# HGRN2 scan stage: the masked level blocks are summed on VectorE before a single output matmul per chunk

A Trainium2 kernel in raw Bass, reviewed for correctness before it was run.

## The reference

~~~python
import math
import jax, jax.numpy as jnp
from jax import lax
import numpy as np
D_MODEL = 1024
BATCH = 1
SEQ = 512
DEPTH = 2
GRID_W = 64
CTX_LEN = 256
EPS = 1e-6
ROPE_THETA = 10000.0
Q_BLOCK = 128
MIX_HALF = D_MODEL // 2
HEAD_DIM = 64
GQA_Q_HEADS = MIX_HALF // HEAD_DIM
GQA_KV_HEADS = GQA_Q_HEADS // 4
GQA_IN = (GQA_Q_HEADS + 2 * GQA_KV_HEADS) * HEAD_DIM
HG_DK = 128
HG_DV = 128
HG_HEADS = MIX_HALF // HG_DV
HG_W = HG_HEADS * HG_DK
HG_IN = 5 * HG_W
GLA_CHUNK = 64
MLA_HEADS = MIX_HALF // HEAD_DIM
MLA_NOPE = 64
MLA_ROPE = 32
MLA_V = 64
MLA_Q_RANK = 384
MLA_KV_RANK = 256
MLA_IN = MLA_Q_RANK + MLA_KV_RANK + MLA_ROPE
S5_WIDTH = MIX_HALF
S5_GROUP = 16
S5_GROUPS = S5_WIDTH // S5_GROUP
S5_STATE = 64
EVEN_IN = GQA_IN + HG_IN
ODD_IN = MLA_IN + S5_WIDTH
MIX_OUT = 2 * MIX_HALF
PEER_HEADS = 8
PEER_KEYS = 128
N_EXPERTS = PEER_KEYS * PEER_KEYS
PEER_TOPK = 16
PEER_QDIM = 256
PEER_HALF = PEER_QDIM // 2
PEER_BLOCK = 128
N_EVEN = (DEPTH + 1) // 2
N_ODD = DEPTH // 2
kernel_name = 'hybrid_gqa_hgrn2_mla_s5_peer_dit'
def _rms_norm(x, g):
    xf = x.astype(jnp.float32)
    y = xf * lax.rsqrt(jnp.mean(xf * xf, axis=-1, keepdims=True) + EPS)
    return (y * g.astype(jnp.float32)).astype(x.dtype)
def _modulate(h, shift, scale):
    return h * (1.0 + scale) + shift
def _axial_angles(rows, rot_dim):
    axis_dim = rot_dim // 2
    inv = ROPE_THETA ** (-jnp.arange(0, axis_dim, 2, dtype=jnp.float32) / axis_dim)
    t = jnp.arange(rows * GRID_W)
    r = (t // GRID_W).astype(jnp.float32)
    col = (t % GRID_W).astype(jnp.float32)
    return r[:, None] * inv, col[:, None] * inv
def _rope_1d(x, ang):
    cos = jnp.cos(ang)[:, None, :]
    sin = jnp.sin(ang)[:, None, :]
    x1, x2 = jnp.split(x.astype(jnp.float32), 2, axis=-1)
    return jnp.concatenate([x1 * cos - x2 * sin, x1 * sin + x2 * cos], axis=-1).astype(x.dtype)
def _rope_2d(x, angs):
    xr, xc = jnp.split(x, 2, axis=-1)
    return jnp.concatenate([_rope_1d(xr, angs[0]), _rope_1d(xc, angs[1])], axis=-1)
def _attend(q, k, v):
    b, hk, g, t, dq = q.shape
    nb = t // Q_BLOCK
    qb = jnp.moveaxis(q.reshape(b, hk, g, nb, Q_BLOCK, dq), 3, 0)
    scale = dq ** -0.5
    def block(qi):
        s = jnp.einsum('bhgqd,bhkd->bhgqk', qi, k).astype(jnp.float32) * scale
        p = jax.nn.softmax(s, axis=-1).astype(v.dtype)
        return jnp.einsum('bhgqk,bhkd->bhgqd', p, v)
    o = lax.map(block, qb)
    return jnp.moveaxis(o, 0, 3).reshape(b, hk, g, t, v.shape[-1])
def _merge_heads(o):
    return o.transpose(0, 3, 1, 2, 4).reshape(o.shape[0], o.shape[3], -1)
def _gqa(pa, pc, qn_g, kn_g, angs, need_ctx):
    nq = GQA_Q_HEADS * HEAD_DIM
    nk = GQA_KV_HEADS * HEAD_DIM
    grp = GQA_Q_HEADS // GQA_KV_HEADS
    def parts(p):
        b_, t_ = p.shape[0], p.shape[1]
        q = _rms_norm(p[..., :nq].reshape(b_, t_, GQA_Q_HEADS, HEAD_DIM), qn_g)
        k = _rms_norm(p[..., nq:nq + nk].reshape(b_, t_, GQA_KV_HEADS, HEAD_DIM), kn_g)
        v = p[..., nq + nk:].reshape(b_, t_, GQA_KV_HEADS, HEAD_DIM)
        return q, k, v
    def qh(a):
        return a.reshape(a.shape[0], a.shape[1], GQA_KV_HEADS, grp, HEAD_DIM).transpose(0, 2, 3, 1, 4)
    def kh(a):
        return a.transpose(0, 2, 1, 3)
    q, k, v = parts(pa)
    qc, kc, vc = parts(pc)
    q = _rope_2d(q, angs)
    k = _rope_2d(k, angs)
    k_all = jnp.concatenate([kh(kc), kh(k)], axis=2)
    v_all = jnp.concatenate([kh(vc), kh(v)], axis=2)
    y = _merge_heads(_attend(qh(q), k_all, v_all))
    yc = _merge_heads(_attend(qh(qc), kh(kc), kh(vc))) if need_ctx else None
    return y, yc
def _gla_scan(q, k, v, logf, s0):
    q, k, v, logf = (a.astype(jnp.float32) for a in (q, k, v, logf))
    b, h, t, dk = q.shape
    n = t // GLA_CHUNK
    def chunks(a):
        return jnp.moveaxis(a.reshape(b, h, n, GLA_CHUNK, a.shape[-1]), 2, 0)
    lower = jnp.tril(jnp.ones((GLA_CHUNK, GLA_CHUNK), dtype=bool))[:, :, None]
    def step(state, blk):
        qc, kc, vc, lc = blk
        cum = jnp.cumsum(lc, axis=2)
        rel = cum[:, :, :, None, :] - cum[:, :, None, :, :]
        dec = jnp.exp(jnp.where(lower, rel, -jnp.inf))
        att = jnp.einsum('bhtc,bhtsc,bhsc->bhts', qc, dec, kc)
        out = (jnp.einsum('bhts,bhsv->bhtv', att, vc)
               + jnp.einsum('bhtc,bhcv->bhtv', qc * jnp.exp(cum), state))
        last = cum[:, :, -1:, :]
        state = (jnp.exp(last[:, :, 0, :, None]) * state
                 + jnp.einsum('bhsc,bhsv->bhcv', kc * jnp.exp(last - cum), vc))
        return state, out
    s_final, o = lax.scan(step, s0, (chunks(q), chunks(k), chunks(v), chunks(logf)))
    return jnp.moveaxis(o, 0, 2).reshape(b, h, t, v.shape[-1]), s_final
def _hgrn2(pa, pc, lb, onorm_g, need_ctx):
    def heads(a):
        return a.reshape(a.shape[0], a.shape[1], HG_HEADS, -1).transpose(0, 2, 1, 3)
    def parts(p):
        q = heads(p[..., :HG_W])
        fs = (heads(p[..., HG_W:2 * HG_W]), heads(p[..., 2 * HG_W:3 * HG_W]))
        i = heads(p[..., 3 * HG_W:4 * HG_W])
        g = p[..., 4 * HG_W:]
        return q, fs, i, g
    def gate(fraw, lbd):
        lbd = lbd[None, :, None, :]
        f = lbd + (1.0 - lbd) * jax.nn.sigmoid(fraw.astype(jnp.float32))
        return 1.0 - f, jnp.log(f)
    q, fs, i, g = parts(pa)
    qc, fcs, ic, gc = parts(pc)
    s_zero = jnp.zeros((pa.shape[0], HG_HEADS, HG_DK, HG_DV), jnp.float32)
    o = 0.0
    oc = 0.0
    for d in range(2):
        fl = (lambda a: jnp.flip(a, axis=2)) if d == 1 else (lambda a: a)
        kc_, lc_ = gate(fcs[d], lb[d])
        k_, l_ = gate(fs[d], lb[d])
        o_ctx, s_ctx = _gla_scan(fl(qc), fl(kc_), fl(ic), fl(lc_), s_zero)
        o_lat, _ = _gla_scan(fl(q), fl(k_), fl(i), fl(l_), s_ctx)
        o = o + fl(o_lat)
        if need_ctx:
            oc = oc + fl(o_ctx)
    def readout(o_, g_):
        o_ = _rms_norm(o_, onorm_g).transpose(0, 2, 1, 3)
        return o_.reshape(o_.shape[0], o_.shape[1], -1) * jax.nn.silu(g_)
    return readout(o, g), (readout(oc, gc) if need_ctx else None)
def _mla(pa, pc, qa_g, w_qup, kva_g, w_kvup, angs, need_ctx):
    r0 = MLA_Q_RANK
    r1 = MLA_Q_RANK + MLA_KV_RANK
    def parts(p, rotate):
        b_, t_ = p.shape[0], p.shape[1]
        q = (_rms_norm(p[..., :r0], qa_g) @ w_qup).reshape(b_, t_, MLA_HEADS, MLA_NOPE + MLA_ROPE)
        kv = (_rms_norm(p[..., r0:r1], kva_g) @ w_kvup).reshape(b_, t_, MLA_HEADS, MLA_NOPE + MLA_V)
        q_nope, q_rope = q[..., :MLA_NOPE], q[..., MLA_NOPE:]
        k_rope = p[..., r1:][:, :, None, :]
        if rotate:
            q_rope = _rope_2d(q_rope, angs)
            k_rope = _rope_2d(k_rope, angs)
        q = jnp.concatenate([q_nope, q_rope], axis=-1)
        k = jnp.concatenate([kv[..., :MLA_NOPE],
                             jnp.broadcast_to(k_rope, (b_, t_, MLA_HEADS, MLA_ROPE))], axis=-1)
        v = kv[..., MLA_NOPE:]
        return q.transpose(0, 2, 1, 3)[:, :, None], k.transpose(0, 2, 1, 3), v.transpose(0, 2, 1, 3)
    q, k, v = parts(pa, True)
    qc, kc, vc = parts(pc, False)
    k_all = jnp.concatenate([kc, k], axis=2)
    v_all = jnp.concatenate([vc, v], axis=2)
    y = _merge_heads(_attend(q, k_all, v_all))
    yc = _merge_heads(_attend(qc, kc, vc)) if need_ctx else None
    return y, yc
def _diag_scan(abar, bu, h0):
    bu = jnp.moveaxis(bu, 1, 0)
    if h0 is not None:
        bu = bu.at[0].add(abar * h0)
    a = jnp.broadcast_to(abar, (bu.shape[0], 1) + abar.shape)
    def combine(l, r):
        return l[0] * r[0], r[0] * l[1] + r[1]
    _, h = lax.associative_scan(combine, (a, bu))
    return jnp.moveaxis(h, 0, 1)
def _s5(ua, uc, a_re, a_im, log_dt, b_re, b_im, c_re, c_im, d_skip, w_glu, b_glu, need_ctx):
    f32 = jnp.float32
    def grp(u):
        return u.astype(f32).reshape(u.shape[0], u.shape[1], S5_GROUPS, S5_GROUP)
    u = grp(ua)
    ucg = grp(uc)
    dsk = d_skip.astype(f32).reshape(S5_GROUPS, S5_GROUP)
    y = dsk * u
    yc = dsk * ucg if need_ctx else None
    for d in range(2):
        fl = (lambda a: jnp.flip(a, axis=1)) if d == 1 else (lambda a: a)
        lam = lax.complex(a_re[d].astype(f32), a_im[d].astype(f32))
        dt = jnp.exp(log_dt[d].astype(f32))[:, None]
        abar = jnp.exp(lam * dt)
        bbar = ((abar - 1.0) / lam)[..., None] * lax.complex(b_re[d].astype(f32), b_im[d].astype(f32))
        cmat = lax.complex(c_re[d].astype(f32), c_im[d].astype(f32))
        h_ctx = _diag_scan(abar, jnp.einsum('btgc,gpc->btgp', fl(ucg), bbar), None)
        h_lat = _diag_scan(abar, jnp.einsum('btgc,gpc->btgp', fl(u), bbar), h_ctx[:, -1])
        y = y + fl(jnp.einsum('gcp,btgp->btgc', cmat, h_lat).real)
        if need_ctx:
            yc = yc + fl(jnp.einsum('gcp,btgp->btgc', cmat, h_ctx).real)
    def glu(y_):
        z = jax.nn.gelu(y_.reshape(y_.shape[0], y_.shape[1], S5_WIDTH), approximate=False)
        return z * jax.nn.sigmoid(z @ w_glu + b_glu)
    return glu(y), (glu(yc) if need_ctx else None)
def _peer(h, wq, keys, u_tab, v_tab):
    shp = h.shape
    blocks = h.reshape(-1, PEER_BLOCK, shp[-1])
    def block(hb):
        n = hb.shape[0]
        q = (hb @ wq).reshape(n, PEER_HEADS, 2, PEER_HALF)
        s = jnp.einsum('thpk,hpnk->thpn', q, keys).astype(jnp.float32)
        s1, i1 = lax.top_k(s[:, :, 0], PEER_TOPK)
        s2, i2 = lax.top_k(s[:, :, 1], PEER_TOPK)
        cand = (s1[..., :, None] + s2[..., None, :]).reshape(n, PEER_HEADS, PEER_TOPK * PEER_TOPK)
        cidx = (i1[..., :, None] * PEER_KEYS + i2[..., None, :]).reshape(n, PEER_HEADS, PEER_TOPK * PEER_TOPK)
        sc, pos = lax.top_k(cand, PEER_TOPK)
        eidx = jnp.take_along_axis(cidx, pos, axis=-1)
        gw = jax.nn.softmax(sc, axis=-1)
        a = jnp.einsum('thkd,td->thk', u_tab[eidx], hb)
        w = (jax.nn.gelu(a.astype(jnp.float32), approximate=False) * gw).astype(hb.dtype)
        return jnp.einsum('thk,thkd->td', w, v_tab[eidx])
    return lax.map(block, blocks).reshape(shp)
def setup_inputs(seed: int = 0) -> dict:
    key = jax.random.key(seed)
    ks = iter(jax.random.split(key, 48))
    f32 = jnp.float32
    def nrm(shape, scale):
        return jax.random.normal(next(ks), shape, f32) * scale
    def gain(shape):
        return 1.0 + 0.02 * jax.random.normal(next(ks), shape, f32)
    d = D_MODEL
    a_im = (jnp.pi * jnp.arange(S5_STATE, dtype=f32)
            + 0.01 * jax.random.normal(next(ks), (N_ODD, 2, S5_GROUPS, S5_STATE), f32))
    return {
        'x': nrm((BATCH, SEQ, d), 1.0),
        'c': nrm((BATCH, d), 1.0),
        'ctx': nrm((BATCH, CTX_LEN, d), 1.0),
        'c_ctx': nrm((d,), 1.0),
        'ada_w': nrm((DEPTH, d, 6 * d), d ** -0.5),
        'ada_b': nrm((DEPTH, 6 * d), 0.02),
        'norm1_g': gain((DEPTH, d)),
        'norm2_g': gain((DEPTH, d)),
        'ev_w_in': nrm((N_EVEN, d, EVEN_IN), d ** -0.5),
        'ev_w_out': nrm((N_EVEN, MIX_OUT, d), MIX_OUT ** -0.5),
        'gqa_qn_g': gain((N_EVEN, HEAD_DIM)),
        'gqa_kn_g': gain((N_EVEN, HEAD_DIM)),
        'hg_lb_logits': nrm((2, N_EVEN + 1, HG_W), 0.5),
        'hg_onorm_g': gain((N_EVEN, HG_DV)),
        'od_w_in': nrm((N_ODD, d, ODD_IN), d ** -0.5),
        'od_w_out': nrm((N_ODD, MIX_OUT, d), MIX_OUT ** -0.5),
        'mla_qa_g': gain((N_ODD, MLA_Q_RANK)),
        'mla_w_qup': nrm((N_ODD, MLA_Q_RANK, MLA_HEADS * (MLA_NOPE + MLA_ROPE)), MLA_Q_RANK ** -0.5),
        'mla_kva_g': gain((N_ODD, MLA_KV_RANK)),
        'mla_w_kvup': nrm((N_ODD, MLA_KV_RANK, MLA_HEADS * (MLA_NOPE + MLA_V)), MLA_KV_RANK ** -0.5),
        's5_a_re': -0.5 + nrm((N_ODD, 2, S5_GROUPS, S5_STATE), 0.01),
        's5_a_im': a_im,
        's5_log_dt': jax.random.uniform(next(ks), (N_ODD, 2, S5_GROUPS), f32,
                                        minval=math.log(1e-3), maxval=math.log(1e-1)),
        's5_b_re': nrm((N_ODD, 2, S5_GROUPS, S5_STATE, S5_GROUP), (2 * S5_GROUP) ** -0.5),
        's5_b_im': nrm((N_ODD, 2, S5_GROUPS, S5_STATE, S5_GROUP), (2 * S5_GROUP) ** -0.5),
        's5_c_re': nrm((N_ODD, 2, S5_GROUPS, S5_GROUP, S5_STATE), S5_STATE ** -0.5),
        's5_c_im': nrm((N_ODD, 2, S5_GROUPS, S5_GROUP, S5_STATE), S5_STATE ** -0.5),
        's5_d': nrm((N_ODD, S5_WIDTH), 1.0),
        's5_w_glu': nrm((N_ODD, S5_WIDTH, S5_WIDTH), S5_WIDTH ** -0.5),
        's5_b_glu': nrm((N_ODD, S5_WIDTH), 0.02),
        'peer_wq': nrm((DEPTH, d, PEER_HEADS * PEER_QDIM), d ** -0.5),
        'peer_keys': nrm((DEPTH, PEER_HEADS, 2, PEER_KEYS, PEER_HALF), PEER_HALF ** -0.5),
        'peer_u': nrm((DEPTH, N_EXPERTS, d), d ** -0.5),
        'peer_v': nrm((DEPTH, N_EXPERTS, d), PEER_HEADS ** -0.5),
        'final_g': gain((d,)),
    }
def reference(x, c, ctx, c_ctx, ada_w, ada_b, norm1_g, norm2_g, ev_w_in, ev_w_out, gqa_qn_g, gqa_kn_g,
              hg_lb_logits, hg_onorm_g, od_w_in, od_w_out, mla_qa_g, mla_w_qup, mla_kva_g, mla_w_kvup,
              s5_a_re, s5_a_im, s5_log_dt, s5_b_re, s5_b_im, s5_c_re, s5_c_im, s5_d, s5_w_glu, s5_b_glu,
              peer_wq, peer_keys, peer_u, peer_v, final_g):
    rows = x.shape[1] // GRID_W
    angs_gqa = _axial_angles(rows, HEAD_DIM)
    angs_mla = _axial_angles(rows, MLA_ROPE)
    lb_all = jnp.cumsum(jax.nn.softmax(hg_lb_logits.astype(jnp.float32), axis=1), axis=1)
    s_c = jax.nn.silu(c)
    s_ctx = jax.nn.silu(c_ctx)
    xc = ctx
    for layer in range(DEPTH):
        need_ctx = layer < DEPTH - 1
        j = layer // 2
        mod = jnp.split((s_c @ ada_w[layer] + ada_b[layer])[:, None, :], 6, axis=-1)
        modc = jnp.split(s_ctx @ ada_w[layer] + ada_b[layer], 6, axis=-1)
        h = _modulate(_rms_norm(x, norm1_g[layer]), mod[0], mod[1])
        hc = _modulate(_rms_norm(xc, norm1_g[layer]), modc[0], modc[1])
        if layer % 2 == 0:
            pa = h @ ev_w_in[j]
            pc = hc @ ev_w_in[j]
            ya, yac = _gqa(pa[..., :GQA_IN], pc[..., :GQA_IN], gqa_qn_g[j], gqa_kn_g[j], angs_gqa, need_ctx)
            yb, ybc = _hgrn2(pa[..., GQA_IN:], pc[..., GQA_IN:],
                             lb_all[:, j].reshape(2, HG_HEADS, HG_DK), hg_onorm_g[j], need_ctx)
            w_out = ev_w_out[j]
        else:
            pa = h @ od_w_in[j]
            pc = hc @ od_w_in[j]
            ya, yac = _mla(pa[..., :MLA_IN], pc[..., :MLA_IN], mla_qa_g[j], mla_w_qup[j],
                           mla_kva_g[j], mla_w_kvup[j], angs_mla, need_ctx)
            yb, ybc = _s5(pa[..., MLA_IN:], pc[..., MLA_IN:], s5_a_re[j], s5_a_im[j], s5_log_dt[j],
                          s5_b_re[j], s5_b_im[j], s5_c_re[j], s5_c_im[j], s5_d[j], s5_w_glu[j],
                          s5_b_glu[j], need_ctx)
            w_out = od_w_out[j]
        x = x + mod[2] * (jnp.concatenate([ya, yb], axis=-1) @ w_out)
        if need_ctx:
            xc = xc + modc[2] * (jnp.concatenate([yac, ybc], axis=-1) @ w_out)
        h = _modulate(_rms_norm(x, norm2_g[layer]), mod[3], mod[4])
        x = x + mod[5] * _peer(h, peer_wq[layer], peer_keys[layer], peer_u[layer], peer_v[layer])
        if need_ctx:
            hc = _modulate(_rms_norm(xc, norm2_g[layer]), modc[3], modc[4])
            xc = xc + modc[5] * _peer(hc, peer_wq[layer], peer_keys[layer], peer_u[layer], peer_v[layer])
    return _rms_norm(x, final_g)
_drawn_inputs = setup_inputs
def setup_inputs(seed=0):
    import zlib
    import numpy as np
    out = dict(_drawn_inputs(seed))
    spreads = {}
    factors = {'gqa_qn_g': 7.35,
     'gqa_kn_g': 8.0,
     'hg_onorm_g': 2.966,
     'mla_qa_g': 8.0,
     'mla_kva_g': 6.332,
     's5_a_re': 200.0,
     's5_b_glu': 64.0,
     'final_g': 24.065,
     's5_a_im': 64.0,
     's5_log_dt': 64.0,
     's5_b_re': 64.0,
     's5_b_im': 64.0,
     's5_c_re': 64.0,
     's5_c_im': 64.0}
    for name, (base, spread) in spreads.items():
        noise = np.random.default_rng([zlib.crc32(name.encode()), seed]).standard_normal(out[name].shape)
        drawn = base * np.exp(spread * noise) if base else spread * noise
        out[name] = __import__('jax').numpy.asarray(drawn.astype(out[name].dtype))
    for name, factor in factors.items():
        out[name] = (out[name] * factor).astype(out[name].dtype)
    return out
~~~

## The kernel before

This version passed the check below.

Parts that the change does not touch are left out, as marked.

~~~python
from contextlib import ExitStack
import numpy as np
import concourse.bass as bass
from concourse import mybir
F32 = mybir.dt.float32
F32R = mybir.dt.float32r
U32 = mybir.dt.uint32
ACT = mybir.ActivationFunctionType
ALU = mybir.AluOpType
AX = mybir.AxisListType
P = 128
D = 1024
DK = D // P
CTX, LAT = 256, 512
T = CTX + LAT
GRID_W = 64
EPS = 1e-6
BANK = 512
GQA_Q, GQA_KV, HEAD = 8, 2, 64
GQA_IN = (GQA_Q + 2 * GQA_KV) * HEAD
HG_HEADS = 4
EVEN_IN = GQA_IN + 5 * 512
MLA_H, MLA_NOPE, MLA_ROPE, MLA_V = 8, 64, 32, 64
MLA_QR, MLA_KVR = 384, 256
MLA_IN = MLA_QR + MLA_KVR + MLA_ROPE
ODD_IN = MLA_IN + 512
S5_G, S5_P, S5_C = 32, 64, 16
S5_WIDTH = S5_G * S5_C
PEER_H, KEYS, TOPK, QDIM = 8, 128, 16, 256
SLOTS = PEER_H * TOPK
EXPERTS = KEYS * KEYS
LOWEST = -3.0e38
FIRST_SEM, SEM_BANK = 100, 64
FETCH_SEM = FIRST_SEM + 2 * SEM_BANK
RING = 16
DENSE_TILES = (3, 2)
VEC = {}
# ... lines 38 to 40 left out
VEC_ROWS = sum(n for _, n in VEC.values())
# ... lines 42 to 49 left out
class Arena:
# ... lines 51 to 58 left out
    def sb(self, name, shape, dt=F32):
        return self.stack.enter_context(self.nc.sbuf_tensor(Arena.fresh(name), shape, dt))
    def sem(self, *names):
# ... lines 62 to 65 left out
        for name in names:
            assert len(self.sems) < SEM_BANK
            self.sems.append(self.nc.alloc_semaphore(Arena.fresh(name), num=base + len(self.sems)))
        got = self.sems[-len(names):]
        return got[0] if len(got) == 1 else got
    def clear(self):
        base = FIRST_SEM + (Arena.stages % 2) * SEM_BANK
        self.nc.gpsimd.sem_clear(range(base, base + len(self.sems)))
        for sem in self.sems:
            self.nc.release_semaphore(sem)
    def block(self):
        return self.stack.enter_context(self.nc.Block())
class ModPiece:
# ... lines 79 to 112 left out
    def to_channels(self, nc, pe, j):
        pe.wait_ge(self.row_ready, j + 1)
        for m in range(self.tiles):
            at = self.at + 2 * (self.tiles * j + m)
            last = nc.tensor.matmul(self.g.ps[:, at:at + 2], self.rows[:, j % 2, m * P:(m + 1) * P],
                                    self.g.pick, start=True, stop=True)
        last.then_inc(self.turned, 1)
    def keep(self, nc, dve):
# ... lines 121 to 140 left out
def stage_load_tokens(nc, g):
    with ExitStack() as stack:
# ... lines 143 to 189 left out
        def _(dve):
            nc.vector.memset(g.ones_d[:], 1.0 / D)
            mod.clear(nc, dve)
            dve.wait_ge(const_loaded, 16)
            nc.vector.tensor_reduce(g.pick, g.ident[:].rearrange("p (c s) -> p s c", s=32)[:, 0:2, :], AX.X, ALU.add)\
                .then_inc(pick_ready, 1)
            for j in range(T // P):
# ... lines 197 to 235 left out
STREAMS = ((1, 0, CTX), (0, CTX, T))
def stage_norm(nc, g, layer, which, t0, hi, lo, room, w_view, blocks, latents_first=False, later=None):
# ... lines 238 to 246 left out
    with ExitStack() as stack:
# ... lines 248 to 256 left out
        spent = sq[:, 2:4].rearrange("p k t -> p (k t)")
        mod = later and ModPiece(a, g, *later, 3 * BANK, 4 * BANK,
                                 rows=spent[:, 0:2 * BANK].rearrange("p (r c) -> p r c", r=2))
        block = a.block()
        ps = g.ps
        SPREAD, SUMS = 0, 2 * BANK
# ... lines 263 to 271 left out
        def _(act):
# ... lines 273 to 276 left out
            for k in range(DK):
                for i, (s, b, e) in enumerate(streams):
                    act.wait_ge(scaled, len(streams) * k + i + 1)
                    nc.scalar.activation(hi[:, k, cols(b, e)], x_n[:, k % 2, cols(b, e)], ACT.Identity,
                                         bias=g.mod[:, layer, shift + k, s:s + 1]).then_inc(hi_ready, 1)
                if mod and k in (4, 7):
                    mod.keep_row(nc, act, (4, 7).index(k))
        @block.tensor
        def _(pe):
            pe.wait_ge(added, DK - 1)
            for m in range(tiles):
                last = nc.tensor.matmul(ps[:, SUMS + m:SUMS + m + 1], sq[:, 0, m * P:(m + 1) * P],
                                        g.ones_d[:, 0:1], start=True, stop=True)
            last.then_inc(summed, 1)
            pe.wait_ge(turn_in, 1)
            for b, e in halves(n):
                last = nc.tensor.matmul(ps[:, SPREAD + b:SPREAD + e], g.ones_d[:],
                                        turned[:, b // P:e // P].rearrange("p m t -> p (m t)"), start=True, stop=True)
            last.then_inc(spread, 1)
            for j in range(mod.n if mod else 0):
# ... lines 297 to 344 left out
W_RING, W_COLS = 2, 256
# ... lines 346 to 349 left out
def stage_project_split(nc, g, name, h_hi, h_lo, w_view, blocks, room, kc=DK):
    RING, SLOTS_PS = W_RING, 4
    widest = max(cols for _, cols, _ in blocks)
    units = [(b, kind, place, out) for b, (_, _, us) in enumerate(blocks) for kind, place, out in us]
    with ExitStack() as stack:
# ... lines 355 to 371 left out
        def _(pe):
            for u, (b, kind, place, _) in enumerate(units):
# ... lines 374 to 378 left out
                for k in range(kc):
                    for i, (w, h) in enumerate(((w_hi, h_hi), (w_hi, h_lo), (w_lo, h_hi))):
                        start, stop = k == 0 and i == 0, k == kc - 1 and i == 2
                        if kind == "chunks":
                            left = h[:, k].rearrange("p (n o) -> p o n", o=S5_L)[:, place]
# ... lines 384 to 413 left out
        def _(dve):
# ... lines 415 to 420 left out
            for u in range(len(units)):
                if u % 2 == 0:
                    dve.wait_ge(summed, u + 1)
                    nc.vector.tensor_copy(units[u][3], result(u)).then_inc(kept_v, 1)
                if u in ends and ends[u] + RING < len(blocks):
                    lo(ends[u] + RING)
        @block.scalar
        def _(act):
# ... lines 429 to 435 left out
            for u in range(len(units)):
                if u % 2:
                    act.wait_ge(summed, u + 1)
                    nc.scalar.copy(units[u][3], result(u)).then_inc(kept_s, 1)
                if u in ends and ends[u] + RING < len(blocks):
                    hi(ends[u] + RING)
def channel_units(out, tiles):
# ... lines 443 to 448 left out
def stage_gqa_heads(nc, g, proj, q_t, k_t, spare, later):
    NT, NH, N = T // P, GQA_Q + GQA_KV, (GQA_Q + GQA_KV) * HEAD
    with ExitStack() as stack:
# ... lines 452 to 471 left out
        def _(dve):
# ... lines 473 to 475 left out
            own.settle()
            own(nc.vector.tensor_reduce(rstd[:], sq[:].rearrange("p t (h c) -> p t h c", c=HEAD), AX.X, ALU.add))
            own.settle()
            nc.vector.tensor_scalar(rstd[:], rstd[:], 1.0 / HEAD, EPS, ALU.mult, ALU.add).then_inc(root_in, 1)
# ... lines 480 to 500 left out
            for t in range(2, NT):
                for axis in range(2):
                    def half(x, i):
                        return x[:, t].rearrange("p (h a i c) -> p h a i c", a=2, i=2, c=16)[:, :, axis, i, :]
                    cos, sin = (rope[:, w, t - 2, axis, :].unsqueeze(1).to_broadcast([P, NH, 16]) for w in range(2))
                    parts = [scratch[:, 2 * axis + w, 0:NH * 16].rearrange("p (h c) -> p h c", c=16)
                             for w in range(2)]
                    parts += [scratch[:, 2 * axis + w, NH * 16:].rearrange("p (h c) -> p h c", c=16)
                              for w in range(2)]
                    own(nc.vector.tensor_tensor(parts[0], half(sq, 0), cos, ALU.mult))
# ... lines 511 to 552 left out
def stage_attention(nc, g, units):
    widest = max(u[1].shape[1] for u in units)
    with ExitStack() as stack:
# ... lines 556 to 568 left out
        TURN = 4 * BANK
# ... lines 570 to 575 left out
        def _(pe):
            def scores(p):
# ... lines 578 to 580 left out
                for i, (lo, hi) in enumerate(parts):
                    for u in (2 * p, 2 * p + 1):
                        q, k = units[u][0], units[u][1]
                        last = nc.tensor.matmul(scores_at(u, lo, hi), q, k[:, lo:hi], start=True, stop=True)
                        if i == len(parts) - 1:
                            last.then_inc(scores_ready, 1)
# ... lines 587 to 616 left out
        def _(dve):
            own = Steps(dve, own_v)
            def maximum(u):
                n = units[u][1].shape[1]
                dve.wait_ge(scores_ready, u + 1)
                if u >= 2:
                    dve.wait_ge(exps_ready, u - 1)
                nc.vector.tensor_reduce(neg_max[:, u % 2], scores_at(u, 0, n), AX.X, ALU.max,
                                        negate=True).then_inc(max_ready, 1)
            def normalise(u):
                n = units[u][1].shape[1]
# ... lines 628 to 671 left out
def build(nc, d, out, until=99, keep=None):
# ... lines 673 to 679 left out
    with ExitStack() as stack:
        a = Arena(nc, stack)
        psum = stack.enter_context(nc.psum_tensor("banks", [P, 8 * BANK], F32))
        g.ps = psum
        g.fetched = [nc.alloc_semaphore(f"fetched{r}", num=FETCH_SEM + r) for r in range(RING)]
# ... lines 685 to 699 left out
HG_LEVELS = (64, 32, 16, 8, 4, 2, 1)
NL = len(HG_LEVELS) + 1
def stage_hgrn2_gates(nc, g, hg, forget, keep_k, cum, spare, later):
    N = HG_HEADS * T
# ... lines 704 to 761 left out
            for d in range(2):
                dve.wait_ge(sig_ready, d + 1)
                for h in range(HG_HEADS):
                    own(nc.vector.tensor_scalar(keep_k[:, d * 4 + h], keep_k[:, d * 4 + h], lb[:, 3, d, h:h + 1],
                                                lb[:, 4, d, h:h + 1], ALU.mult, ALU.add))
                own.settle()
                nc.vector.tensor_scalar(keep_k[:, d * 4:d * 4 + 4], keep_k[:, d * 4:d * 4 + 4], 1e-19, None,
                                        ALU.max).then_inc(f_ready, 1)
            for d in range(2):
                dve.wait_ge(log_ready, d + 1)
                own(nc.vector.tensor_scalar(keep_k[:, d * 4:d * 4 + 4], keep_k[:, d * 4:d * 4 + 4], -1.0, 1.0,
                                            ALU.mult, ALU.add))
                for h in range(HG_HEADS):
                    src, out = forget[:, h], cum[:, d * 4 + h]
                    if d:
                        src, out = src[:, ::-1], out[:, ::-1]
                    last = nc.vector.tensor_tensor_scan(out, restart[:, d][:, ::-1] if d else restart[:, d], src,
                                                        0.0, ALU.mult, ALU.add)
                    if h < HG_HEADS - 1:
                        own(last)
                last.then_inc(cum_done, 1)
            mod.keep(nc, dve)
def stage_hgrn2_scan(nc, g, hg, hg_v, keep_k, cum, y_t):
    NC = T // P
    units = [(d, h) for d in range(2) for h in range(HG_HEADS)]
    orders = [list(range(NC)), [1, 0] + list(range(NC - 1, 1, -1))]
    with ExitStack() as stack:
        a = Arena(nc, stack)
        masks = a.sb("masks", [P, NL * P])
        z_even = a.sb("z", [P, len(HG_LEVELS), T])
        expo = a.sb("expo", [P, 2, T])
        q_dec_even = a.sb("q_dec", [P, T])
        k_dec = a.sb("k_dec", [P, T])
        k_tok = a.sb("k_tok", [P, T])
        last_decs = a.sb("last_dec", [P, 2, NC])
        spent = hg[:, 1:3].rearrange("p d h t -> p (d h) t")
        z_of = (z_even[:], spent[:, 0:len(HG_LEVELS)])
        q_dec_of = (q_dec_even[:], spent[:, len(HG_LEVELS)])
        state = a.sb("state", [P, 2, P])
        pairs = a.sb("pairs", [P, 2, NL * P])
        (mask_loaded, expo_in, expo_out, z_ready, multiplied, k_turned, k_tok_ready, gram_ready, pairs_ready,
         out_ready, out_kept, update_ready, state_ready, own_v) = a.sem(
            "mask_loaded", "expo_in", "expo_out", "z_ready", "multiplied", "k_turned", "k_tok_ready", "gram_ready",
            "pairs_ready", "out_ready", "out_kept", "update_ready", "state_ready", "own_v")
        block = a.block()
        ps = g.ps
        E = len(HG_LEVELS) + 2
        GRAM, TURN, OUT, UPD = 0, 4 * BANK, 6 * BANK, 7 * BANK
        def sides(m, x, d):
            v = x.rearrange("p (b i t) -> p b i t", i=2, t=m)
            r = v[:, :, 0, m - 1:m] if d == 0 else v[:, :, 1, 0:1]
            return v[:, :, 1 - d, :], v[:, :, d, :], r.to_broadcast([P, T // (2 * m), m])
        shares = [range(E * i // NC, E * (i + 1) // NC) for i in range(NC)]
        @block.sync
        def _(sp):
            for d in range(2):
                if d:
                    sp.wait_ge(pairs_ready, HG_HEADS * NC)
                sp.dma_start(masks[:], g.d["k_hg_masks"][d]).then_inc(mask_loaded, 16)
        @block.scalar
        def _(act):
            def exponentials(u, steps):
                for e in steps:
                    act.wait_ge(expo_in, u * E + e + 1)
                    d, h = units[u]
                    source = cum[:, d * 4 + h] if e == len(HG_LEVELS) else expo[:, e % 2]
                    nc.scalar.activation(expo[:, e % 2], source, ACT.Exp).then_inc(expo_out, 1)
            exponentials(0, range(E))
            for u, (d, h) in enumerate(units):
                act.wait_ge(k_turned, u + 1)
                nc.scalar.copy(k_tok[:], ps[:, TURN:TURN + T]).then_inc(k_tok_ready, 1)
                for i, c in enumerate(orders[d]):
                    if u + 1 < len(units):
                        exponentials(u + 1, shares[i])
                    if d == 0:
                        act.wait_ge(out_ready, u * NC + i + 1)
                        nc.scalar.copy(y_t[:, 4 + h, c * P:(c + 1) * P], ps[:, OUT:OUT + P]).then_inc(out_kept, 1)
        @block.gpsimd
        def _(pool):
            for u, (d, h) in enumerate(units):
                q, k = hg[:, 0, h], keep_k[:, d * 4 + h]
                if u >= 2:
                    pool.wait_ge(out_ready, (u - 1) * NC)
                for e in range(E):
                    x = expo[:, e % 2]
# ... lines 847 to 858 left out
        def _(dve):
            own = Steps(dve, own_v)
            def prepare(u, steps):
# ... lines 862 to 866 left out
                def differences(e):
# ... lines 868 to 871 left out
                    if e < len(HG_LEVELS):
                        m = HG_LEVELS[e]
                        cq, ck, r = sides(m, c, d)
                        xq, xk, _ = sides(m, x, d)
                        own(nc.vector.tensor_tensor(xq, cq, r, ALU.subtract))
                        nc.vector.tensor_tensor(xk, r, ck, ALU.subtract).then_inc(expo_in, 1)
                    elif e == len(HG_LEVELS):
                        dve.sem_inc(expo_in, 1)
                    else:
                        nc.vector.tensor_tensor(x.rearrange("p (n t) -> p n t", t=P), last_of.to_broadcast([P, NC, P]),
                                                c.rearrange("p (n t) -> p n t", t=P), ALU.subtract).then_inc(expo_in, 1)
                if u >= 2 and 0 in steps:
                    dve.wait_ge(out_ready, (u - 1) * NC)
                if 0 in steps:
                    differences(0)
                for e in steps:
                    if e + 1 < E:
                        differences(e + 1)
                    dve.wait_ge(expo_out, u * E + e + 1)
                    x = expo[:, e % 2]
                    if e < len(HG_LEVELS):
                        m = HG_LEVELS[e]
                        own(nc.vector.tensor_tensor(sides(m, z[:, e], d)[0], sides(m, x, d)[0], sides(m, q, d)[0],
                                                    ALU.mult))
                        if e == len(HG_LEVELS) - 1:
                            own.settle()
                            dve.sem_inc(z_ready, 1)
                    elif e == len(HG_LEVELS):
                        own(nc.vector.tensor_copy(last_dec.unsqueeze(2),
                                                  x.rearrange("p (n t) -> p n t", t=P)[:, :, 0:1] if d else
                                                  x.rearrange("p (n t) -> p n t", t=P)[:, :, P - 1:P]))
            prepare(0, range(E))
            for u, (d, h) in enumerate(units):
                last_dec = last_decs[:, u % 2]
                def mask_pairs(i, u=u):
                    n = u * NC + i
                    dve.wait_ge(gram_ready, n + 1)
                    if n >= 2:
                        dve.wait_ge(out_ready, n - 1)
                    nc.vector.tensor_tensor(pairs[:, n % 2], ps[:, GRAM + (n % 2) * 1024:GRAM + (n % 2) * 1024 + 1024],
                                            masks[:], ALU.mult).then_inc(pairs_ready, 1)
                dve.wait_ge(mask_loaded, 16 * (d + 1))
                mask_pairs(0)
                for i, ch in enumerate(orders[d]):
                    n = u * NC + i
                    if i + 1 < NC:
                        mask_pairs(i + 1)
                    dve.wait_ge(update_ready, n + 1)
                    if i >= 1:
                        dve.wait_ge(state_ready, n)
                    if i == 0:
                        nc.vector.tensor_copy(state[:, i % 2], ps[:, UPD:UPD + P]).then_inc(state_ready, 1)
                    else:
                        nc.vector.scalar_tensor_tensor(out=state[:, i % 2], in0=state[:, 1 - i % 2],
                                                       scalar=last_dec[:, ch:ch + 1], in1=ps[:, UPD:UPD + P],
                                                       op0=ALU.mult, op1=ALU.add).then_inc(state_ready, 1)
                    if d == 1:
                        dve.wait_ge(out_ready, n + 1)
                        out = y_t[:, 4 + h, ch * P:(ch + 1) * P]
                        nc.vector.tensor_tensor(out, out, ps[:, OUT:OUT + P], ALU.add).then_inc(out_kept, 1)
                    if u + 1 < len(units):
                        prepare(u + 1, shares[i])
        @block.tensor
        def _(pe):
            for u, (d, h) in enumerate(units):
                unit = d * 4 + h
                z, q_dec = z_of[u % 2], q_dec_of[u % 2]
                pe.wait_ge(multiplied, (u + 1) * E)
                if u:
                    pe.wait_ge(k_tok_ready, u)
                for c in range(NC):
                    last = nc.tensor.transpose(ps[:, TURN + c * P:TURN + (c + 1) * P], k_dec[:, c * P:(c + 1) * P],
                                               g.ident[:])
                last.then_inc(k_turned, 1)
                def gram(i, u=u, d=d, h=h, unit=unit, z=z):
                    n = u * NC + i
                    t = slice(orders[d][i] * P, (orders[d][i] + 1) * P)
                    at = GRAM + (n % 2) * 1024
                    if n >= 2:
                        pe.wait_ge(pairs_ready, n - 1)
                    for e in range(len(HG_LEVELS)):
                        nc.tensor.matmul(ps[:, at + e * P:at + (e + 1) * P], z[:, e, t], z[:, e, t],
                                         start=True, stop=True)
                    e = NL - 1
                    nc.tensor.matmul(ps[:, at + e * P:at + (e + 1) * P], keep_k[:, unit, t], hg[:, 0, h, t],
                                     start=True, stop=True).then_inc(gram_ready, 1)
                pe.wait_ge(z_ready, u + 1)
                gram(0)
                pe.wait_ge(k_tok_ready, u + 1)
                for i, c in enumerate(orders[d]):
                    n = u * NC + i
                    if i + 1 < NC:
                        gram(i + 1)
                    v = hg_v[:, c, h * P:(h + 1) * P]
                    if n:
                        pe.wait_ge(state_ready, n)
                    nc.tensor.matmul(ps[:, UPD:UPD + P], k_tok[:, c * P:(c + 1) * P], v, start=True, stop=True)\
                        .then_inc(update_ready, 1)
                    pe.wait_ge(pairs_ready, n + 1)
                    if n:
                        pe.wait_ge(out_kept, n)
                    if i:
                        nc.tensor.matmul(ps[:, OUT:OUT + P], state[:, 1 - i % 2], q_dec[:, c * P:(c + 1) * P],
                                         start=True, stop=False)
                    for e in range(NL):
                        last = nc.tensor.matmul(ps[:, OUT:OUT + P], v, pairs[:, n % 2, e * P:(e + 1) * P],
                                                start=(i == 0 and e == 0), stop=(e == NL - 1))
                    last.then_inc(out_ready, 1)
def stage_hgrn2_readout(nc, g, hg, y_t, w, w_rows):
    with ExitStack() as stack:
        a = Arena(nc, stack)
        sq = a.sb("sq", [P, HG_HEADS, T])
        silu = hg[:, 3]
        NT = T // P
        rstd = a.sb("rstd", [P, HG_HEADS, NT])
        turned = sq[:].rearrange("p h (m t) -> p h m t", t=P)
        squared, summed, root_in, rooted, turn_in, spread, silu_ready, normed, w_loaded, own_v = a.sem(
            "squared", "summed", "root_in", "rooted", "turn_in", "spread", "silu_ready", "normed", "w_loaded",
            "own_v")
        block = a.block()
        ps = g.ps
        SUMS = 7 * BANK + 256
        gain = g.vec[:, VEC["onorm"][0]:VEC["onorm"][0] + 1]
        @block.sync
        def _(sp):
            load_rows(sp, w, w_rows, w_loaded)
            sp.wait_ge(w_loaded, 16 * len(w_rows))
        @block.scalar
        def _(act):
            for h in range(HG_HEADS):
                nc.scalar.activation(sq[:, h], y_t[:, 4 + h], ACT.Square).then_inc(squared, 1)
            act.wait_ge(root_in, 1)
            nc.scalar.activation(rstd[:], rstd[:], ACT.Sqrt).then_inc(rooted, 1)
            nc.scalar.activation(silu, hg[:, 3], ACT.Silu).then_inc(silu_ready, 1)
        @block.tensor
        def _(pe):
            for h in range(HG_HEADS):
                pe.wait_ge(squared, h + 1)
                for m in range(NT):
                    at = SUMS + h * NT + m
                    last = nc.tensor.matmul(ps[:, at:at + 1], sq[:, h, m * P:(m + 1) * P], g.ones_d[:, 0:1],
                                            start=True, stop=True)
            last.then_inc(summed, 1)
            for h in range(HG_HEADS):
                pe.wait_ge(turn_in, h + 1)
                for lo, hi in halves(T):
                    last = nc.tensor.matmul(ps[:, h * 1024 + lo:h * 1024 + hi], g.ones_d[:],
                                            turned[:, h, lo // P:hi // P].rearrange("p m t -> p (m t)"),
                                            start=True, stop=True)
                last.then_inc(spread, 1)
        @block.vector
# ... lines 1023 to 1049 left out
def stage_mix_out(nc, g, layer, y_t, t0, w):
    n = T - t0
    with ExitStack() as stack:
# ... lines 1053 to 1064 left out
        def _(pe):
            for m in range(DK):
# ... lines 1067 to 1070 left out
                for k in range(DK):
                    if m == 0:
                        pe.wait_ge(y_lo_ready, k + 1)
                    for i, (u, y) in enumerate(((w_hi, y_hi), (w_hi, y_lo), (w_lo, y_hi))):
                        for lo, hi in halves(n):
                            last = nc.tensor.matmul(ps[:, at + lo:at + hi], u[:, m % 2, k], y[:, k, lo:hi],
                                                    start=(k == 0 and i == 0), stop=(k == DK - 1 and i == 2))
                last.then_inc(summed, 1)
        @block.scalar
# ... lines 1080 to 1114 left out
def stage_scores(nc, g, layer, q_t, scores_d, x_d, n):
    NT, G2 = n // P, 2 * PEER_H
    with ExitStack() as stack:
# ... lines 1118 to 1138 left out
        def _(pe):
# ... lines 1140 to 1144 left out
            for t in range(NT):
# ... lines 1146 to 1148 left out
                for i in range(G2):
                    last = nc.tensor.matmul(ps[:, at + i * P:at + (i + 1) * P], q_t[:, i, t * P:(t + 1) * P],
                                            keys_t[:, i], start=True, stop=True)
                last.then_inc(scored, 1)
        @block.scalar
# ... lines 1154 to 1163 left out
TB, QUAD, HOTS, GROUP = 32, 4, 4, 4
U_RING, U_ROWS, V_RING, V_ROWS, GATE_ROWS = 8, 3, 16, 8, 16
ROUTE_STEPS = 31
WIDE, NARROW = 4, 4
PAIRS = WIDE * TOPK + (TOPK - WIDE) * NARROW
# ... lines 1169 to 1202 left out
def stage_peer_activate(nc, g, layer, hi, lo, scores_d, acts_d, table, plan, expert, weight):
# ... lines 1204 to 1206 left out
    HALF = DK // 2
    with ExitStack() as stack:
# ... lines 1209 to 1251 left out
        TURN, ACTS, GATE, H = 0, 2 * BANK, 4 * BANK, 6 * BANK
# ... lines 1253 to 1260 left out
        def _(sp):
# ... lines 1262 to 1269 left out
            def store_parts(events):
                for kind, q in events:
                    if kind == "quad" and q % (TB // QUAD) == TB // QUAD - 1:
                        at = q // (TB // QUAD)
                        sp.wait_ge(kept, plan.at[kind, q] + 1)
# ... lines 1275 to 1280 left out
            for i in range(KEYS):
                if U_ROWS <= i + U_ROWS - 1 < KEYS and i:
                    load(i + U_ROWS - 1)
                if i:
# ... lines 1285 to 1299 left out
        def _(pool):
            def fetch(s):
# ... lines 1302 to 1306 left out
                pool.indirect_dma_start(
                    out=ring[:, s % U_RING, :], out_offset=None, in_=rows_of_u,
                    in_offset=bass.IndirectOffsetOnAxis(ap=expert[:, t, s % SLOTS:s % SLOTS + 1], axis=0))\
                    .then_inc(fetched[s % U_RING], 16)
            for s in range(plan.rows):
                fetch(s)
        @block.tensor
        def _(pe):
# ... lines 1315 to 1323 left out
            def products(i, half):
                pe.wait_ge(ut_ready, 2 * i + half + 1)
                if half == 0 and i >= 2:
                    pe.wait_ge(gelued, i - 1)
                out = ps[:, ACTS + i % 2 * BANK:ACTS + i % 2 * BANK + ND]
# ... lines 1329 to 1333 left out
            def turn_h(j):
# ... lines 1335 to 1337 left out
                for k in range(DK):
                    out = ps[:, H + k * P:H + (k + 1) * P]
                    nc.tensor.matmul(out, hi[:, k, t * P:(t + 1) * P], ident_r[:], start=True, stop=False)
                    last = nc.tensor.matmul(out, lo[:, k, t * P:(t + 1) * P], ident_r[:], start=False, stop=True)
                last.then_inc(h_turned, 1)
            def gates(events):
                for event in events:
# ... lines 1345 to 1356 left out
                    else:
                        pe.wait_ge(hot_ready, q + 1)
                        pe.wait_ge(first_ready, q + 1)
                        for j in range(QUAD):
                            last = nc.tensor.matmul(out[:, j * P:(j + 1) * P], first_hot[:, q % HOTS, j],
                                                    gate_hot[:, q % HOTS, j], start=True, stop=True)
                    last.then_inc(multiplied, 1)
            pe.wait_ge(ident_ready, 1)
# ... lines 1365 to 1378 left out
        def _(act):
# ... lines 1380 to 1391 left out
            def keep(events):
                for event in events:
# ... lines 1394 to 1402 left out
                    else:
                        at, t = divmod(q * QUAD, TB)
                        if t == 0 and at >= 2:
                            act.wait_ge(part_stored[at % 2], 16 * (at // 2))
                        nc.scalar.copy(part[:, at % 2, :, t:t + QUAD], bank.rearrange("p (t m) -> p m t", m=P))\
# ... lines 1408 to 1453 left out
        def _(dve):
# ... lines 1455 to 1468 left out
            def lookup(i, step):
# ... lines 1470 to 1479 left out
                else:
                    own(nc.vector.tensor_reduce(found[:, i], hot, AX.X, ALU.add))
            def route(rank, step):
                t = plan.order[rank]
# ... lines 1484 to 1495 left out
                elif step == 16:
# ... lines 1497 to 1500 left out
                    for lo_a, hi_a, n_b, c in ((0, WIDE, TOPK, 0), (WIDE, TOPK, NARROW, WIDE * TOPK)):
                        shape = [P, PEER_H, hi_a - lo_a, n_b]
                        pairs = cand[:, :, c:c + (hi_a - lo_a) * n_b].rearrange("p h (a b) -> p h a b", b=n_b)
                        own(nc.vector.tensor_tensor(pairs, sides[:, :, 0, lo_a:hi_a].unsqueeze(3).to_broadcast(shape),
                                                    sides[:, :, 1, 0:n_b].unsqueeze(2).to_broadcast(shape), ALU.add))
                elif step < 19:
# ... lines 1507 to 1535 left out
                elif step < 28:
                    before = [d for d in plan.order[:rank] if d < plan.dense]
                    if step == 27 and before:
                        dve.wait_ge(multiplied, plan.at["slots", before[-1]] + 1)
                    lookup(0, step - 25)
# ... lines 1541 to 1552 left out
            def normalise(rank):
                t = plan.order[rank]
                dve.wait_ge(soft_out, rank + 1)
                own(nc.vector.tensor_reduce(gate_sum[:], gate[:, gate_of(t)], AX.X, ALU.add))
                own.settle()
                own(nc.vector.reciprocal(gate_sum[:], gate_sum[:]))
# ... lines 1559 to 1581 left out
            for s in range(plan.end):
# ... lines 1583 to 1593 left out
                rank, step = s // 32 + 1, s % 32
                if rank < NT and step < ROUTE_STEPS:
                    route(rank, step)
                for past in range(1, NT):
                    if s == plan.normal_row(past):
                        normalise(past)
                while q < plan.quads and plan.quad_row(q) <= s:
                    one_hots(q)
                    q += 1
# ... lines 1603 to 1607 left out
def stage_peer_mix(nc, g, layer, acts_d, table, x_d, plan, expert, weight, spans):
    ND, NG = plan.dense * P, plan.fetched
    GROUPS, BANKS, PER = KEYS // GROUP, 4, plan.rows // (KEYS // GROUP)
    RESIDENT = ND * DK <= BANKS * BANK
    rows_of_v = g.d["peer_v"].rearrange("l e d -> (l e) d")
    v_rows = g.d["peer_v"][layer].rearrange("(a b) d -> a b d", b=KEYS)
    with ExitStack() as stack:
# ... lines 1615 to 1629 left out
        ACC = 4 * BANK
# ... lines 1631 to 1641 left out
        def _(sp):
            for j in range(KEYS):
                i, r = divmod(j, GROUP)
                if r == 0 and j >= V_ROWS:
                    sp.wait_ge(y_done, groups_done(i - V_ROWS // GROUP + 1))
                if j % GATE_ROWS == 0:
# ... lines 1648 to 1656 left out
        def _(pool):
            for s in range(plan.rows):
# ... lines 1659 to 1661 left out
                pool.indirect_dma_start(
                    out=ring[:, s % V_RING, :], out_offset=None, in_=rows_of_v,
                    in_offset=bass.IndirectOffsetOnAxis(ap=expert[:, t, s % SLOTS:s % SLOTS + 1], axis=0))\
                    .then_inc(fetched[s % V_RING], 16)
        @block.scalar
# ... lines 1667 to 1671 left out
        def _(pe):
# ... lines 1673 to 1678 left out
            for i in range(GROUPS):
                if RESIDENT:
                    for j in range(i * GROUP, (i + 1) * GROUP):
                        ready(j)
                        for m in range(DK):
                            last = product(j, m, j == 0 and m * ND % BANK == 0,
                                           j == KEYS - 1 and (m + 1) * ND % BANK == 0)
                    last.then_inc(y_done, 1)
                else:
# ... lines 1688 to 1705 left out
        def _(dve):
# ... lines 1707 to 1721 left out
            def weighted_row(s):
                t, k = divmod(s, SLOTS)
                if t and k == 0:
                    dve.wait_ge(half_kept, t)
                    nc.vector.tensor_tensor(y_tok[:, t - 1], y_tok[:, t - 1], acc(1), ALU.add).then_inc(summed, 1)
# ... lines 1727 to 1739 left out
            for i in range(GROUPS):
                for m in range(DK):
                    u = i * DK + m
                    for s in range(u * PER // DK, (u + 1) * PER // DK):
                        weighted_row(s)
                    if i + 1 < GROUPS and m % 2 == 0:
                        multiply((i + 1) * GROUP + m // 2)
                    if u and not RESIDENT:
                        add(u - 1)
            if RESIDENT:
# ... lines 1750 to 1767 left out
def stage_rms_channels(nc, g, x, kc, gain, factor=1.0):
    n = x.shape[2]
    with ExitStack() as stack:
# ... lines 1771 to 1779 left out
        SPREAD, SUMS = 0, 2 * BANK
# ... lines 1781 to 1821 left out
def stage_mla_heads(nc, g, q_a, kv_a, k_rope, q_t, k_t, v_tok):
    QH, KH = MLA_NOPE + MLA_ROPE, MLA_NOPE + MLA_V
    NQ, NK = MLA_QR // P, MLA_KVR // P
    with ExitStack() as stack:
# ... lines 1826 to 1838 left out
        SWAP = 6 * BANK
# ... lines 1840 to 1860 left out
        def _(pe):
# ... lines 1862 to 1877 left out
            for h in range(MLA_H + 1):
# ... lines 1879 to 1881 left out
                nc.tensor.matmul(ps[0:MLA_ROPE, SWAP + (h % 2) * BANK:SWAP + (h % 2 + 1) * BANK], swap[:], x,
                                 start=True, stop=True).then_inc(swapped, 1)
        @block.scalar
        def _(act):
# ... lines 1886 to 1923 left out
TWO_PI = 6.283185
ROUND = 1.5 * 2.0 ** 23
# ... lines 1926 to 1929 left out
def stage_s5(nc, g, u_n, z_t, later):
    N, L = 2 * S5_TILES, S5_L
    with ExitStack() as stack:
# ... lines 1933 to 1959 left out
        kernels_d = nc.dram_tensor("s5_kernels", (S5_C, 8, 4, 15 * S5_C), F32).ap()
# ... lines 1961 to 1984 left out
        TR = 4 * BANK
        U_ROUNDS, W_ROUNDS, BATCHES = 8, 16, 8
# ... lines 1987 to 2467 left out
def peer(nc, g, layer, t0, until=99):
    n = T - t0
    spans = [(0, LAT, CTX, 0)] + ([(LAT, T, 0, 1)] if t0 == 0 else [])
    with ExitStack() as stack:
# ... lines 2472 to 2474 left out
        scores_d = nc.dram_tensor(f"scores{layer}", (n // P, P, 2 * PEER_H, KEYS), F32).ap()
        acts_d = nc.dram_tensor(f"activations{layer}", (KEYS, P, nd), F32).ap()
        table = nc.dram_tensor(f"gate_table{layer}", (P, nd // TB, KEYS, TB), F32).ap()
        x_d = nc.dram_tensor(f"x_kept{layer}", (P, DK, T), F32).ap()
# ... lines 2479 to 2628 left out
def constants():
# ... lines 2630 to 2644 left out
    return {"k_rope_mla": np.ascontiguousarray(np.stack([cos, sin], 1)), "k_rope_swap": swap,
            "k_s5_steps": np.tile(steps, (P, 1)),
            "k_hg_masks": masks.reshape(2, P, NL * P), "k_ident": np.eye(P, dtype=np.float32),
            "k_iota": np.tile(np.arange(P, dtype=np.float32), (P, 1)), "k_rope_gqa": np.ascontiguousarray(gqa)}
def kernel(**inputs):
# ... lines 2650 to 2654 left out
    d = {name: nc.dram_tensor(name, v.shape, mybir.dt.from_np(v.dtype), kind="ExternalInput").ap()
         for name, v in arrays.items()}
    out = nc.dram_tensor("out", (1, LAT, D), F32, kind="ExternalOutput").ap()
# ... lines 2658 to 2661 left out
~~~

## The change

The chunked HGRN2 scan builds eight masked Gram blocks per chunk and used to multiply each by the values on TensorE, accumulating eight matmuls in the output bank. The blocks share the same left operand, so this version masks them into one scratch tile, sums over the level axis with a VectorE reduction, and issues one output matmul. TensorE does one matmul per chunk in place of eight. The double-buffered `pairs` tile shrinks from 2 × 1024 to 2 × 128 columns.

~~~diff
--- before.py
+++ after.py
@@ -797,9 +797,10 @@
         spent = hg[:, 1:3].rearrange("p d h t -> p (d h) t")
         z_of = (z_even[:], spent[:, 0:len(HG_LEVELS)])
         q_dec_of = (q_dec_even[:], spent[:, len(HG_LEVELS)])
         state = a.sb("state", [P, 2, P])
-        pairs = a.sb("pairs", [P, 2, NL * P])
+        masked = a.sb("masked", [P, NL * P])
+        pairs = a.sb("pairs", [P, 2, P])
         (mask_loaded, expo_in, expo_out, z_ready, multiplied, k_turned, k_tok_ready, gram_ready, pairs_ready,
          out_ready, out_kept, update_ready, state_ready, own_v) = a.sem(
             "mask_loaded", "expo_in", "expo_out", "z_ready", "multiplied", "k_turned", "k_tok_ready", "gram_ready",
             "pairs_ready", "out_ready", "out_kept", "update_ready", "state_ready", "own_v")
@@ -907,10 +908,15 @@
                     n = u * NC + i
                     dve.wait_ge(gram_ready, n + 1)
                     if n >= 2:
                         dve.wait_ge(out_ready, n - 1)
-                    nc.vector.tensor_tensor(pairs[:, n % 2], ps[:, GRAM + (n % 2) * 1024:GRAM + (n % 2) * 1024 + 1024],
-                                            masks[:], ALU.mult).then_inc(pairs_ready, 1)
+                    if n:
+                        dve.wait_ge(pairs_ready, n)
+                    own(nc.vector.tensor_tensor(masked[:], ps[:, GRAM + (n % 2) * 1024:GRAM + (n % 2) * 1024 + 1024],
+                                                masks[:], ALU.mult))
+                    own.settle()
+                    nc.vector.tensor_reduce(out=pairs[:, n % 2], in_=masked[:].rearrange("p (e t) -> p t e", t=P),
+                                            op=ALU.add, axis=AX.X).then_inc(pairs_ready, 1)
                 dve.wait_ge(mask_loaded, 16 * (d + 1))
                 mask_pairs(0)
                 for i, ch in enumerate(orders[d]):
                     n = u * NC + i
@@ -972,12 +978,10 @@
                         pe.wait_ge(out_kept, n)
                     if i:
                         nc.tensor.matmul(ps[:, OUT:OUT + P], state[:, 1 - i % 2], q_dec[:, c * P:(c + 1) * P],
                                          start=True, stop=False)
-                    for e in range(NL):
-                        last = nc.tensor.matmul(ps[:, OUT:OUT + P], v, pairs[:, n % 2, e * P:(e + 1) * P],
-                                                start=(i == 0 and e == 0), stop=(e == NL - 1))
-                    last.then_inc(out_ready, 1)
+                    nc.tensor.matmul(ps[:, OUT:OUT + P], v, pairs[:, n % 2], start=(i == 0), stop=True)\
+                        .then_inc(out_ready, 1)
 def stage_hgrn2_readout(nc, g, hg, y_t, w, w_rows):
     with ExitStack() as stack:
         a = Arena(nc, stack)
         sq = a.sb("sq", [P, HG_HEADS, T])
~~~

## The check

The check is the build for the chip, then a run in the instruction-level simulator with its race detector on. The run must end, and the outputs must be finite and agree with the reference within bounds. The ways it can end:

A. it passes
B. a data race: two accesses to the same memory (SBUF, PSUM or DRAM) that nothing orders, a PSUM bank conflict among them
C. a semaphore race: a wait that different increments can meet, or an increment or clear that is not ordered with a wait and can change what the wait sees
D. deadlock or hang: instructions wait on each other for ever, whether the build finds the cycle, the simulator stops, or the run times out
E. NaN or inf turns up in an output or on the way
F. wrong values: finite, but they differ from the reference by more than the check allows
G. a read of memory that was never written or still holds another tile's data, or an access out of bounds
H. the build refuses the kernel: no space, an operand or instruction that the hardware rules do not allow, or a check of the builder such as low-precision accumulation
I. the chip stops the program with an error

## The review, before the run

**Algebra and layout.** The old code accumulated `v`ᵀ times block e for e = 0..7. Every block had the same `v`, so summing first gives the same product. The view `masked[:].rearrange("p (e t) -> p t e", t=P)` is [128, 128, 8] with element (p, t, e) = `masked[p, e*128+t]`. Reducing over X gives [128, 128], which is the shape of `pairs[:, n % 2]`. NL is 8, so the 1024 PSUM columns, `masks` and `masked` all have equal length, and no unwritten column is read.

**`masked`, the place that deserves the least trust.** It has a single buffer, used by all 48 chunks (8 units × 6).
- Read after write: the multiply is wrapped in `own(...)` and followed by `own.settle()`, so the reduce starts after the multiply has landed. This matters because the Trainium skill's VectorE page says program order alone does not make a same-engine read-after-write safe.
- Write after read: before trip n's multiply stands `if n: dve.wait_ge(pairs_ready, n)`. Only the reduce increments `pairs_ready`, once per trip, so the value n means reduces 0..n-1 have finished.
- Calls to `mask_pairs` come in strictly rising n: `mask_pairs(0)` first, then `mask_pairs(i + 1)` up to 5 within each unit. The count therefore matches across units.

**`pairs`.** Trip n writes slot n % 2, which the output matmul of n-2 last read. `dve.wait_ge(out_ready, n - 1)` means outputs 0..n-2 are done. PE reads after `pe.wait_ge(pairs_ready, n + 1)`, which now follows the reduce, the actual writer.

**GRAM banks.** Trips alternate between banks 0-1 and 2-3. PE rewrites a pair only after `pe.wait_ge(pairs_ready, n - 1)`. The multiply that reads PSUM is settled before the reduce that increments, so the wait still covers the PSUM read, one step removed.

**`masks` reload.** SP waits for `pairs_ready` to reach 24 before loading the second direction. By then all 24 multiplies of direction 0 are settled. DVE then waits for `mask_loaded` at 32.

**OUT bank.** For i = 0 there is one matmul with start and stop both set. For i > 0 the state product starts the group and the pairs product has start=False, stop=True. The group stays within bank 6, and `out_kept` still guards its reuse. `out_ready` still rises once per chunk, so the ScalarE, GpSimd and DVE waits on it keep their meaning. The state product sits ahead of the incrementing matmul on the same in-order queue, as before.

**Deadlock.** The two new waits concern only earlier DVE instructions. `own_v` and `pairs_ready` are both raised by DVE work already issued. Mask n+1 needs output n-1, which needs pairs n-1 and state n-2, and DVE produced both earlier. The cross-engine pattern is unchanged.

**Semaphore race.** No second engine increments `pairs_ready` or, in the code shown, `own_v`. `own` is the `Steps` object already used by `prepare` in the same function, and extra settles can only strengthen its ordering.

**Build.** The masked and paired tiles fall from 8 KiB to 5 KiB per partition. Everything is F32, so no low-precision accumulation arises. The multiply has one PSUM input and one SBUF input. A strided reduce over X already exists in `g.ident[:].rearrange("p (c s) -> p s c", s=32)`. The keywords `out=`, `in_=`, `op=`, `axis=` differ from the positional calls elsewhere, which leaves a small risk.

**Numerics.** Each (s, t) pair should belong to at most one level, so the level sum mostly adds zeros. Even if masks overlapped, linearity would hold and only rounding would move. A product of zero with inf would already have been NaN in the old multiply. A last-bit change could in principle flip a close top-k choice in the later PEER stage, which is unlikely to break the bound.

Chances: A 0.91, B 0.03, C 0.01, D 0.01, E 0.005, F 0.015, G 0.005, H 0.01, I 0.005.

Forecast: A

## The result

The version passed the check. It also gave the right result on a Trainium2 chip.

## An earlier try

An earlier version of this change failed with a data race:

~~~text
RaceCondition: Single-core race (core 0)
WRITE(masked) without proper synchronization with prior op READ(masked) which is DVE instruction #410, but this WRITE is only synchronized with DVE instructions through #409.
Prior Instruction I-4745 : DVE TensorReduce wait:S[own_v_5]>=16 out=[dt.float32@pairs_set:[[256, 128], [1, 128]]] in=[dt.float32@masked_set:[[1024, 128], [1, 128], [128, 8]]] op=AluOpType.add axis=AxisListType.X  update:S[pairs_ready]++1
Current Instruction I-4747 : DVE TensorTensor wait:S[gram_ready]>=2 out=[dt.float32@masked_set:[[1024, 128], [1, 1024]]] in=[dt.float32@banks_set+1024:[[4096, 128], [1, 1024]], dt.float32@masks_set:[[1024, 128], [1, 1024]]] op=AluOpType.mult  update:S[own_v_5]++1
~~~

From that version to this one:

~~~diff
--- before.py
+++ after.py
@@ -903,18 +903,20 @@
                                                   x.rearrange("p (n t) -> p n t", t=P)[:, :, P - 1:P]))
             prepare(0, range(E))
             for u, (d, h) in enumerate(units):
                 last_dec = last_decs[:, u % 2]
                 def mask_pairs(i, u=u):
                     n = u * NC + i
                     dve.wait_ge(gram_ready, n + 1)
                     if n >= 2:
                         dve.wait_ge(out_ready, n - 1)
+                    if n:
+                        dve.wait_ge(pairs_ready, n)
                     own(nc.vector.tensor_tensor(masked[:], ps[:, GRAM + (n % 2) * 1024:GRAM + (n % 2) * 1024 + 1024],
                                                 masks[:], ALU.mult))
                     own.settle()
                     nc.vector.tensor_reduce(out=pairs[:, n % 2], in_=masked[:].rearrange("p (e t) -> p t e", t=P),
                                             op=ALU.add, axis=AX.X).then_inc(pairs_ready, 1)
                 dve.wait_ge(mask_loaded, 16 * (d + 1))
                 mask_pairs(0)
                 for i, ch in enumerate(orders[d]):
                     n = u * NC + i
~~~

## Which parts matter

Each of these was run through the same check:

- the change without its part at lines 911 to 912 (from `nc.vector.tensor_tensor(pairs[:, n % 2], ps[:, GRAM + (n % 2) * 1024:G`) of the kernel before: was refused by the build ("AssertionError: tensor_tensor free size mismatch: AP[0] has 128 elements per partition, AP[1] has 1024 elements per partition /   line 2556, in layer_even: stage_hgrn2_scan(nc, g, hg, hg_v, keep_k, cum, y_t) /   line 859, in stage_hgrn2_scan: @block.vector")
- the change without its part at lines 976 to 979 (from `for e in range(NL):`) of the kernel before: was refused by the build ("IndexError: slice (Some(128), Some(256), None) for dimension 2 is out of range [0, 128] for [128, 2, 128] /   line 697, in build: layer_even(nc, g, until) /   line 2563, in layer_even: stage_hgrn2_scan(nc, g, hg, hg_v, keep_k, cum, y_t)")

## Why

The change puts one scratch tile, `masked`, between a VectorE multiply and a VectorE reduce. It is used again on all 48 chunks (8 units of 6), so the riskiest place is the hand-over of that tile inside one engine.

**Reuse of `masked`.** The earlier try differs from this version by exactly two lines: `if n:` and `dve.wait_ge(pairs_ready, n)`. Without them the detector reported a WRITE to `masked` that was not ordered after a READ.

The flagged multiply waits on `gram_ready` at 2. Since `dve.wait_ge(gram_ready, n + 1)` sets that value, it is trip n = 1, and the reader is the reduce of trip 0. `mask_pairs(0)` is followed directly by `mask_pairs(1)` in VectorE's program. At n = 1 the `out_ready` wait under `if n >= 2` does not exist; where it does, its value n - 1 covers reduces 0..n-2 and not the one just before.

The report says the write is synchronized with DVE only through #409, while the reduce is #410. `own.settle()` comes before the reduce, so it cannot cover it. The reduce raises only `pairs_ready`, so a wait on that semaphore orders it directly. The value n means that reduces 0..n-1 have finished.

Two slips in the value would matter (both not run). Waiting for n - 1 would ask for 0 at n = 1, which leaves the reduce of trip 0 uncovered as in the earlier try. Waiting for n + 1 would hang, because the increment it needs comes from the reduce behind it on the same engine.

**From multiply to reduce.** `own(...)` counts the multiply and `own.settle()` precedes the reduce. The tool text shows the resulting wait, `own_v_5` >= 16, on the reduce. Dropping the settle would leave the read of `masked` unordered with its write (not run).

**GRAM banks.** PE refills a pair of banks after `pe.wait_ge(pairs_ready, n - 1)`. The increment moved from the instruction that reads PSUM to the reduce after it. It still covers the PSUM read, because the reduce starts only after the settled multiply.

**`pairs` slots.** Slot n % 2 is rewritten under `dve.wait_ge(out_ready, n - 1)`, so the output matmul of n - 2 has finished. PE reads the slot after `pe.wait_ge(pairs_ready, n + 1)`, which the actual writer raises.

**Output group.** At i = 0 the single matmul has `start=(i == 0)` true, so it opens the group. At later i the state product opens it and the pairs product adds to it. A constant `start=True` would have discarded the state term (not run).

**The values.** Eight matmuls with the same `v` are replaced by one matmul on the sum. The view `"p (e t) -> p t e"` puts the level axis last, so the reduction over X sums levels for each column. The order `p e t` would have reduced over columns instead, 8 results for an output of 128 columns (not run).

**The two halves belong together.** With the old multiply kept, the build stopped on 128 against 1024 elements. With the old output loop kept, it stopped on slice 128:256 of a dimension of 128. These runs show that the shapes tie the halves together, and nothing about ordering or numerics.

**Not settled.** The report of the earlier try names one pair of instructions. It does not show which later trips were also unordered, or whether other waits happened to cover them. No run removes the settle, and none shows how far the new summation order moves the output.

## On a chip

This version gave the right result on a Trainium2 chip, so the simulator pass is borne out there, though a right result does not by itself prove that an ordering is needed. The Trainium skill's VectorE page reports measured stale reads between consecutive VectorE instructions with no semaphore, which supports the settle. Nothing shown measures on a chip the opposite case, a write over a tile that the preceding reduce may still be reading.

## The review in hindsight

The review forecast A and was right. The deciding step was its write-after-read entry for `masked`: "Only the reduce increments `pairs_ready`, once per trip, so the value n means reduces 0..n-1 have finished." It named that tile as the place that deserves the least trust, and the earlier try failed at that place when the wait was absent. It also checked that n rises strictly across units, which the count depends on.

It kept the two directions apart: the settle for the read after the write, the new wait for the write after the read. Treating the settle as enough for both would have missed the race that the tool reported.

The deadlock paragraph is slightly thin. It says mask n+1 needs output n-1, pairs n-1 and state n-2, and leaves out `pe.wait_ge(out_kept, n)`. In direction 0 ScalarE raises that semaphore after its share of exponentials, which need `expo_in` from VectorE. Those steps belong to earlier trips in VectorE's program, so the conclusion stands. The doubt over the keyword arguments was answered by the build.

## What to carry to other kernels

When one instruction is split in two through a single scratch tile reused on every trip, check both directions on the same engine: the second instruction must wait for the first, and the next trip's first must wait for this trip's second. A settle placed between the two covers only the first direction. Check the earliest trips by number, since a guard such as `if n >= 2` leaves trip 1 without that wait, and check the later ones too, since a wait sized for two slots does not reach the trip just before. If a semaphore increment moves to the later instruction, check that it still covers what the earlier one read.
